# A change to a kernel

A Trainium2 kernel in Tile. Each change is traced through the code before it is run; then its result is given, and at the end why.

## The inputs

From the reference program:

~~~python
D_MODEL = 2048
BATCH = 1
SEQ = 256
DEPTH = 2
MIX_WIDTH = D_MODEL
HEAD_DIM = 128
Q_BLOCK = 128
SB_WIDTH = MIX_WIDTH // 2
SB_HEADS = SB_WIDTH // HEAD_DIM
SC_WIDTH = MIX_WIDTH - SB_WIDTH
SC_GROUPS = SC_WIDTH // HEAD_DIM
CONV_WIDTH = 3
CHUNK = 128
SG_WIDTH = MIX_WIDTH // 2
SG_GROUP_DIM = 128
SG_GROUPS = SG_WIDTH // SG_GROUP_DIM
FOX_WIDTH = MIX_WIDTH - SG_WIDTH
FOX_HEADS = FOX_WIDTH // HEAD_DIM
IN_AB = 3 * SB_WIDTH + 3 * SC_WIDTH
IN_CD = 2 * SG_WIDTH + 3 * FOX_WIDTH + FOX_HEADS
D_FF = 5632
EPS = 1e-6
kernel_name = "hybrid_stickbreak_shortconv_chunkgmlp_fox_block"
_drawn_inputs = setup_inputs
def setup_inputs(seed: int = 0) -> dict:
    key = jax.random.key(seed)
    ks = iter(jax.random.split(key, 32))
    f32 = jnp.float32
    def w(shape, fan_in):
        return jax.random.normal(next(ks), shape, f32) * (fan_in ** -0.5)
    def gain(n):
        return 1.0 + 0.02 * jax.random.normal(next(ks), (n,), f32)
    inp = {}
    inp["x"] = jax.random.normal(next(ks), (BATCH, SEQ, D_MODEL), f32)
    inp["l0_mix_norm_g"] = gain(D_MODEL)
    inp["l0_w_in"] = w((D_MODEL, IN_AB), D_MODEL)
    inp["l0_sc_conv_w"] = w((CONV_WIDTH, SC_WIDTH), CONV_WIDTH)
    inp["l0_w_out"] = w((MIX_WIDTH, D_MODEL), MIX_WIDTH)
    inp["l0_ffn_norm_g"] = gain(D_MODEL)
    inp["l0_ffn_up"] = w((D_MODEL, 2 * D_FF), D_MODEL)
    inp["l0_ffn_conv_w"] = w((CONV_WIDTH, 2 * D_FF), CONV_WIDTH)
    inp["l0_ffn_down"] = w((D_FF, D_MODEL), D_FF)
    inp["l1_mix_norm_g"] = gain(D_MODEL)
    inp["l1_w_in"] = w((D_MODEL, IN_CD), D_MODEL)
    inp["l1_fox_b_f"] = 1.0 + 0.5 * jax.random.normal(next(ks), (FOX_HEADS,), f32)
    inp["l1_sg_w"] = w((SG_GROUPS, CHUNK, CHUNK), CHUNK)
    inp["l1_sg_b"] = 1.0 + 0.1 * jax.random.normal(next(ks), (SG_GROUPS, CHUNK), f32)
    inp["l1_sg_norm_g"] = gain(SG_WIDTH)
    inp["l1_w_out"] = w((MIX_WIDTH, D_MODEL), MIX_WIDTH)
    inp["l1_ffn_norm_g"] = gain(D_MODEL)
    inp["l1_ffn_up"] = w((D_MODEL, 2 * D_FF), D_MODEL)
    inp["l1_ffn_conv_w"] = w((CONV_WIDTH, 2 * D_FF), CONV_WIDTH)
    inp["l1_ffn_down"] = w((D_FF, D_MODEL), D_FF)
    inp["final_norm_g"] = gain(D_MODEL)
    return inp
def setup_inputs(seed=0):
    import zlib
    import numpy as np
    out = dict(_drawn_inputs(seed))
    spreads = {}
    factors = {'l0_ffn_norm_g': 4.036,
     'l1_mix_norm_g': 4.796,
     'l1_sg_norm_g': 72.167,
     'l1_ffn_norm_g': 23.494,
     'final_norm_g': 23.655,
     'l1_sg_b': 2.948,
     'l1_fox_b_f': 2.993}
    for name, (base, spread) in spreads.items():
        noise = np.random.default_rng([zlib.crc32(name.encode()), seed]).standard_normal(out[name].shape)
        drawn = base * np.exp(spread * noise) if base else spread * noise
        out[name] = __import__('jax').numpy.asarray(drawn.astype(out[name].dtype))
    for name, factor in factors.items():
        out[name] = (out[name] * factor).astype(out[name].dtype)
    return out
~~~

## The kernel

This version passes the check below.

~~~python
import math
from collections import deque
from contextlib import ExitStack
import concourse.bass as bass
import concourse.tile as tile
from concourse import mybir
from concourse._compat import with_exitstack
F32 = mybir.dt.float32
F32R = mybir.dt.float32r
BF16 = mybir.dt.bfloat16
AF = mybir.ActivationFunctionType
ALU = mybir.AluOpType
AX = mybir.AxisListType
P = 128
T = 256
D = 2048
KD = D // P
DFF = 5632
HD = 128
NEG = -3.0e38
EPS = 1e-6
QSCALE = HD ** -0.5
GELU_C = math.sqrt(2.0 / math.pi)
RAW_BUFS = 5
HI_BUFS = 4
LO_BUFS = 4
ACT_BUFS = 18
T1_BUFS = 20
T2_BUFS = 4
MM_BUFS = 5
AT_BUFS = 3
HP = 400
START = [("x", 0), ("w", 0), ("x", 1), ("w", 1), ("x", 2), ("w", 2), ("x", 3), ("w", 3)]
@with_exitstack
def trunk(
    ctx: ExitStack,
    tc: tile.TileContext,
    x,
    l0_mix_norm_g,
    l0_w_in,
    l0_sc_conv_w,
    l0_w_out,
    l0_ffn_norm_g,
    l0_ffn_up,
    l0_ffn_conv_w,
    l0_ffn_down,
    l1_mix_norm_g,
    l1_w_in,
    l1_fox_b_f,
    l1_sg_w,
    l1_sg_b,
    l1_sg_norm_g,
    l1_w_out,
    l1_ffn_norm_g,
    l1_ffn_up,
    l1_ffn_conv_w,
    l1_ffn_down,
    final_norm_g,
    out,
):
    nc = tc.nc
    cp = ctx.enter_context(tc.tile_pool(name="cp", bufs=1))
    rawp = ctx.enter_context(tc.tile_pool(name="rawp", bufs=RAW_BUFS))
    hip = ctx.enter_context(tc.tile_pool(name="hip", bufs=HI_BUFS))
    lop = ctx.enter_context(tc.tile_pool(name="lop", bufs=LO_BUFS))
    actp = ctx.enter_context(tc.tile_pool(name="actp", bufs=ACT_BUFS))
    t1p = ctx.enter_context(tc.tile_pool(name="t1p", bufs=T1_BUFS))
    t2p = ctx.enter_context(tc.tile_pool(name="t2p", bufs=T2_BUFS))
    smp = ctx.enter_context(tc.tile_pool(name="smp", bufs=8))
    mmp = ctx.enter_context(tc.tile_pool(name="mmp", bufs=MM_BUFS, space=bass.MemoryType.PSUM))
    atp = ctx.enter_context(tc.tile_pool(name="atp", bufs=AT_BUFS, space=bass.MemoryType.PSUM))
    uid = [0]
    def nm(s):
        uid[0] += 1
        return f"{s}_{uid[0]}"
    def t1(s="t"):
        return t1p.tile([P, T], F32, tag="t1", name=nm(s))
    def t2(s="u"):
        return t2p.tile([P, 768], F32, tag="t2", name=nm(s))
    def at(s="at"):
        return atp.tile([P, 512], F32, tag="at", name=nm(s))
    def small(w=1):
        return smp.tile([P, 8], F32, tag="sm", name=nm("sm"))[:, :w]
    ident = cp.tile([P, P], F32, name="ident")
    nc.gpsimd.memset(ident, 1.0)
    nc.gpsimd.affine_select(out=ident, in_=ident, pattern=[[-1, P]], compare_op=ALU.is_equal,
                            fill=0.0, base=0, channel_multiplier=1)
    ones = cp.tile([P, P], F32, name="ones")
    nc.gpsimd.memset(ones, 1.0)
    nc.scalar.activation(small(2), ones[:, :2], AF.Sqrt)
    nones = cp.tile([P, P], F32, name="nones")
    nc.gpsimd.memset(nones, -1.0)
    ntri = cp.tile([P, P], F32, name="ntri")
    nc.gpsimd.affine_select(out=ntri, in_=nones, pattern=[[-1, P]], compare_op=ALU.is_ge,
                            fill=0.0, base=0, channel_multiplier=1)
    ntri_r = cp.tile([P, P], F32R, name="ntri_r")
    nc.vector.tensor_copy(ntri_r, ntri)
    nones_r = cp.tile([P, P], F32R, name="nones_r")
    nc.vector.tensor_copy(nones_r, nones)
    idb = cp.tile([P, P], BF16, name="idb")
    nc.vector.tensor_copy(idb, ident)
    m01 = cp.tile([P, P], F32, name="m01")
    nc.gpsimd.affine_select(out=m01, in_=ones, pattern=[[1, P]], compare_op=ALU.is_gt,
                            fill=0.0, base=0, channel_multiplier=-1)
    zb = cp.tile([P, P], BF16, name="zb")
    nc.gpsimd.memset(zb, 0.0)
    sb_neg = cp.tile([P, P], BF16, name="sb_neg")
    nc.gpsimd.affine_select(out=sb_neg, in_=zb, pattern=[[1, P]], compare_op=ALU.is_gt,
                            fill=NEG, base=0, channel_multiplier=-1)
    fx_neg = cp.tile([P, P], BF16, name="fx_neg")
    nc.gpsimd.affine_select(out=fx_neg, in_=zb, pattern=[[-1, P]], compare_op=ALU.is_ge,
                            fill=NEG, base=0, channel_multiplier=1)
    g0row = cp.tile([KD, P], F32, name="g0row")
    nc.scalar.dma_start(g0row, l0_mix_norm_g.rearrange("(r p) -> r p", p=P))
    NV = 4 * KD + 8 + 24
    vrow = cp.tile([NV, P], F32, name="vrow")
    g0 = cp.tile([P, KD], F32, name="g0")
    vec = cp.tile([P, NV], F32, name="vec")
    def gcol(i, kt):
        if i == 0:
            return g0[:, kt:kt + 1]
        return vec[:, (i - 1) * KD + kt:(i - 1) * KD + kt + 1]
    def sgn(g):
        return vec[:, 4 * KD + g:4 * KD + g + 1]
    def scw(k, g):
        c = 4 * KD + 8 + k * 8 + g
        return vec[:, c:c + 1]
    waiting, active, limit = deque(), [], [1]
    def tick():
        while waiting and len(active) < limit[0]:
            active.append(waiting.popleft())
        for t in list(active):
            if next(t, 0) == 0:
                active.remove(t)
    def drain():
        while waiting or active:
            tick()
    def rsqrt_of(dst, ss, scale, mk):
        v = mk()
        nc.vector.tensor_scalar(out=v, in0=ss, scalar1=scale[0], scalar2=scale[1], op0=ALU.mult, op1=ALU.add)
        s = mk()
        nc.scalar.activation(s, v, AF.Sqrt)
        r = mk()
        nc.vector.reciprocal(r, s)
        nc.vector.tensor_mul(s, r, r)
        nc.vector.tensor_mul(s, s, v)
        nc.vector.tensor_scalar(out=s, in0=s, scalar1=-0.5, scalar2=1.5, op0=ALU.mult, op1=ALU.add)
        nc.vector.tensor_mul(dst, r, s)
    res = [[cp.tile([P, 512], F32, tag=f"res{b}{g}", name=f"res{b}{g}") for g in range(4)] for b in range(2)]
    sst = cp.tile([P, 2, 4], F32, name="sst")
    rstd = cp.tile([P, T], F32, name="rstd")
    rtok = cp.tile([P, 2], F32, name="rtok")
    xg = [None] * KD
    def squares(g):
        for b in range(2):
            junk = actp.tile([P, 512], F32, tag="act", name=nm("junk"))
            nc.scalar.activation(junk, res[b][g], AF.Square, accum_out=sst[:, b, g:g + 1])
    def make_xg(src, kt, i):
        xg[kt] = cp.tile([P, 2, T], F32R, tag=f"xg{kt}", name=nm("xg"))
        nc.scalar.activation(xg[kt][:, 0, :], src, AF.Copy, scale=gcol(i, kt))
        nc.vector.scalar_tensor_tensor(out=xg[kt][:, 1, :], in0=src, scalar=gcol(i, kt),
                                       in1=xg[kt][:, 0, :].bitcast(F32), op0=ALU.mult, op1=ALU.subtract)
    def to_features(g, i):
        for n in range(4):
            px = at("px")
            for b in range(2):
                nc.tensor.transpose(px[:, b * P:(b + 1) * P], res[b][g][:, n * P:(n + 1) * P], ident)
            make_xg(px[:, :T], g * 4 + n, i)
    def norm_task(delay):
        for _ in range(delay):
            yield 1
        ss = small(2)
        nc.vector.tensor_reduce(out=ss, in_=sst, axis=AX.X, op=ALU.add)
        rsqrt_of(rtok, ss, (1.0 / D, EPS), lambda: small(2))
        yield 1
        ps = at("ss")
        for b in range(2):
            d = t1("dg")[:, :P]
            nc.vector.tensor_scalar(out=d, in0=ident, scalar1=rtok[:, b:b + 1], scalar2=None, op0=ALU.mult)
            nc.tensor.matmul(ps[:, b * P:(b + 1) * P], lhsT=ones, rhs=d, start=(b == 0), stop=True,
                             skip_group_check=True)
        nc.scalar.copy(rstd, ps[:, :T])
        yield 1
    def load(w, r0, col0, halves=False):
        raw = rawp.tile([P, 4, 512], F32, tag="raw", name=nm("raw"))
        src = w[r0:r0 + 512, col0:col0 + 512].rearrange("(k p) n -> p k n", p=P)
        if halves:
            step = 1 if halves == 2 else 2
            for k in range(0, 4, step):
                nc.sync.dma_start(raw[:, k:k + step], src[:, k:k + step])
        else:
            nc.sync.dma_start(raw, src)
        return raw
    def split(rawv, shape=(2, 512), parts=1):
        hi = hip.tile([P, *shape], F32R, tag="hi", name=nm("hi"))
        lo = lop.tile([P, *shape], F32R, tag="lo", name=nm("lo"))
        step = shape[0] // parts
        for i in range(0, shape[0], step):
            c = slice(i, i + step)
            nc.scalar.copy(hi[:, c], rawv[:, c])
            nc.vector.tensor_tensor(out=lo[:, c], in0=rawv[:, c], in1=hi[:, c].bitcast(F32), op=ALU.subtract)
        return hi, lo
    def mm2(ps, hi, lo, a, start, stop):
        nc.tensor.matmul(ps, lhsT=hi, rhs=a.rearrange("p s t -> p (s t)"), start=start, stop=False)
        nc.tensor.matmul(ps[:, :T], lhsT=lo, rhs=a[:, 0, :], start=False, stop=stop)
    def new_ps():
        return mmp.tile([P, 512], F32, tag="mm", name=nm("mm"))
    early = []
    def gemm(w, row0, col0, acts, order=None, pre=None):
        nj = len(acts) // 4
        order = order or list(range(nj))
        pss = [new_ps() for _ in range(4)]
        for j in order:
            if pre and j == 0:
                pre(0)
            by_row = pre is not None and j < 3
            raw = early[j] if pre else load(w, row0 + j * 512, col0)
            for h in range(2):
                if by_row:
                    hi, lo = split(raw[:, 2 * h:2 * h + 2, :], parts=2 if j == 0 else 1)
                    ns, ks = range(4), range(2)
                else:
                    hi, lo = split(raw[:, :, h * 256:(h + 1) * 256], (4, 256))
                    ns, ks = range(2), range(4)
                for n in ns:
                    for k in ks:
                        m, kt = (n, j * 4 + 2 * h + k) if by_row else (2 * h + n, j * 4 + k)
                        mm2(pss[m], hi[:, k, n * P:(n + 1) * P], lo[:, k, n * P:(n + 1) * P],
                            acts[kt], kt == order[0] * 4, kt == order[-1] * 4 + 3)
                tick()
                if pre and h == 0 and j < 3:
                    pre(j + 1)
        return pss
    def gemm_tok(w, row0, col0, acts, order=None):
        pss = [new_ps() for _ in range(2)]
        order = order or list(range(len(acts) // 4))
        for j in order:
            raw = load(w, row0 + j * 512, col0)
            for h in range(2):
                hi, lo = split(raw[:, 2 * h:2 * h + 2, :])
                for k in range(2):
                    kt = j * 4 + h * 2 + k
                    first, last = kt == order[0] * 4, kt == order[-1] * 4 + 3
                    for b in range(2):
                        ah = acts[kt][:, 0, b * P:(b + 1) * P]
                        al = acts[kt][:, 1, b * P:(b + 1) * P]
                        nc.tensor.matmul(pss[b], lhsT=ah, rhs=hi[:, k, :], start=first, stop=False)
                        nc.tensor.matmul(pss[b], lhsT=ah, rhs=lo[:, k, :], start=False, stop=False)
                        nc.tensor.matmul(pss[b], lhsT=al, rhs=hi[:, k, :], start=False, stop=last)
                tick()
        return pss
    def tokens_of(w, col0):
        outs = []
        for b, ps in enumerate(gemm_tok(w, 0, col0, xg)):
            y = actp.tile([P, 512], F32, tag="act", name=nm("vt"))
            nc.scalar.activation(y, ps, AF.Copy, scale=rtok[:, b:b + 1])
            outs.append(y)
        return outs
    def split_act(src):
        a = actp.tile([P, 2, T], F32R, tag="act", name=nm("act"))
        nc.scalar.copy(a[:, 0, :], src)
        nc.vector.tensor_tensor(out=a[:, 1, :], in0=src, in1=a[:, 0, :].bitcast(F32), op=ALU.subtract)
        return a
    def evac(ps, scale=None):
        y = t1("y")
        with tc.high_priority(offset=HP):
            nc.scalar.copy(y, ps[:, T:])
            nc.vector.tensor_tensor(out=y, in0=ps[:, :T], in1=y, op=ALU.add)
        if scale is None:
            nc.vector.tensor_mul(y, y, rstd)
        else:
            nc.vector.scalar_tensor_tensor(out=y, in0=y, scalar=scale, in1=rstd, op0=ALU.mult, op1=ALU.mult)
        return y
    def proj(w, col0, scale=None, pre=None):
        return [evac(ps, scale) for ps in gemm(w, 0, col0, xg, pre=pre)]
    def conv3(y, wc):
        a = t1("cv")
        nc.scalar.activation(a, y, AF.Copy, scale=wc(2))
        nc.vector.scalar_tensor_tensor(out=a[:, 1:], in0=y[:, :T - 1], scalar=wc(1), in1=a[:, 1:],
                                       op0=ALU.mult, op1=ALU.add)
        nc.vector.scalar_tensor_tensor(out=a[:, 2:], in0=y[:, :T - 2], scalar=wc(0), in1=a[:, 2:],
                                       op0=ALU.mult, op1=ALU.add)
        return a
    def add_res(w, row0, acts, done=None, order=None):
        for g in range(4):
            pss = gemm_tok(w, row0, g * 512, acts, order)
            with tc.high_priority(offset=HP):
                for b in range(2):
                    nc.vector.tensor_add(res[b][g], pss[b], res[b][g])
            if done:
                done(g)
    def to_norm(i):
        def done(g):
            squares(g)
            to_features(g, i)
        return done
    def attend(pA, pB, v, h):
        po = at("po")
        nc.tensor.matmul(po[:, :T], lhsT=v[0][:, h * P:(h + 1) * P], rhs=pA, start=True, stop=False)
        nc.tensor.matmul(po[:, P:T], lhsT=v[1][:, h * P:(h + 1) * P], rhs=pB, start=False, stop=True)
        a = actp.tile([P, 2, T], F32R, tag="act", name=nm("act"))
        nc.scalar.copy(a[:, 0, :], po[:, :T])
        nc.vector.tensor_tensor(out=a[:, 1, :], in0=po[:, :T], in1=a[:, 0, :].bitcast(F32), op=ALU.subtract)
        return a
    mm = nc.tensor.matmul
    def stick(dst, idx, qs, ks, v, h0):
        zA, zB = at("zA"), at("zB")
        A = zA.rearrange("p (h t) -> p h t", h=2)
        B = zB[:, :T].rearrange("p (h t) -> p h t", h=2)
        zB = zB[:, :T]
        flags = dict(skip_group_check=True)
        for i in range(2):
            mm(A[:, i, :], lhsT=ks[h0 + i][:, :P], rhs=qs[h0 + i], start=(i == 0), stop=True, **flags)
            mm(B[:, i, :], lhsT=ks[h0 + i][:, P:T], rhs=qs[h0 + i][:, P:T], start=(i == 0), stop=True, **flags)
        e, sp = t2("e"), t2("sp")
        mask = m01.unsqueeze(1).to_broadcast([P, 2, P])
        for z, c in ((zA, slice(0, 512)), (zB, slice(512, 768))):
            nc.scalar.activation(e[:, c], z, AF.Abs)
            nc.scalar.activation(e[:, c], e[:, c], AF.Exp, scale=-1.0)
            nc.scalar.activation(e[:, c], e[:, c], AF.Ln, bias=ones[:, 0:1])
            nc.vector.scalar_tensor_tensor(out=sp[:, c], in0=z, scalar=0.0, in1=e[:, c], op0=ALU.max, op1=ALU.add)
        spA = sp[:, :512].rearrange("p (h t) -> p h t", h=2)
        spB = sp[:, 512:].rearrange("p (h t) -> p h t", h=2)
        nc.vector.tensor_mul(spA[:, :, :P], spA[:, :, :P], mask)
        nc.vector.tensor_mul(spB, spB, mask)
        parts = []
        for c in (slice(0, 512), slice(512, 768)):
            hi = actp.tile([P, 512], F32R, tag="act", name=nm("sh"))[:, :c.stop - c.start]
            lo = actp.tile([P, 512], F32R, tag="act", name=nm("sl"))[:, :c.stop - c.start]
            nc.scalar.copy(hi, sp[:, c])
            nc.vector.tensor_tensor(out=lo, in0=sp[:, c], in1=hi.bitcast(F32), op=ALU.subtract)
            parts.append((hi, lo))
        yield 1
        yield 1
        yield 1
        yield 1
        for x_ in parts[0]:
            mm(zA, lhsT=ntri_r, rhs=x_, start=False, stop=False, **flags)
        for x_ in parts[1]:
            mm(A[:, :, P:], lhsT=nones_r, rhs=x_, start=False, stop=False, **flags)
            mm(zB, lhsT=ntri_r, rhs=x_, start=False, stop=False, **flags)
        for i in range(2):
            mm(A[:, i, :P], lhsT=idb, rhs=sb_neg, start=False, stop=True, **flags)
            mm(B[:, i, :], lhsT=idb, rhs=sb_neg, start=False, stop=True, **flags)
        nc.scalar.activation(e[:, :512], zA, AF.Exp)
        nc.scalar.activation(e[:, 512:], zB, AF.Exp)
        yield 1
        yield 1
        for i in range(2):
            dst[idx + i] = attend(e[:, i * T:(i + 1) * T], e[:, 512 + i * P:512 + (i + 1) * P], v, h0 + i)
            yield 1
    xr = x.rearrange("(b p) d -> p b d", p=P)
    for what, j in START:
        if what == "w":
            early.append(load(l0_w_in, j * 512, 0, 2 if j == 0 else j < 3))
            continue
        for b in range(2):
            nc.sync.dma_start(res[b][j], xr[:, b, j * 512:(j + 1) * 512])
    def bring_x(j):
        if j == 0:
            pv = at("pv")
            nc.tensor.transpose(pv[:, :KD], g0row, ident[:KD, :KD])
            nc.vector.tensor_copy(g0, pv[:, :KD])
        to_features(j, 0)
        squares(j)
        if j == 3:
            active.append(norm_task(1))
    def vectors():
        for i, g in enumerate([l0_ffn_norm_g, l1_mix_norm_g, l1_ffn_norm_g, final_norm_g]):
            nc.scalar.dma_start(vrow[i * KD:(i + 1) * KD, :], g.rearrange("(r p) -> r p", p=P))
        nc.scalar.dma_start(vrow[4 * KD:4 * KD + 8, :], l1_sg_norm_g.rearrange("(r p) -> r p", p=P))
        nc.scalar.dma_start(vrow[4 * KD + 8:NV, :], l0_sc_conv_w.rearrange("k (r p) -> (k r) p", p=P))
        yield 1
        yield 1
        yield 1
        pv = at("pv")
        nc.tensor.transpose(pv[:, :NV], vrow, ident[:NV, :NV])
        nc.vector.tensor_copy(vec, pv[:, :NV])
    mix = [None] * KD
    for g in range(2):
        qs = proj(l0_w_in, g * 512, QSCALE, pre=bring_x if g == 0 else None)
        if g == 0:
            waiting.append(vectors())
        ks = proj(l0_w_in, 1024 + g * 512)
        v = tokens_of(l0_w_in, 2048 + g * 512)
        if g == 0:
            nc.scalar.activation(small(2), rstd[:, :2], AF.Ln)
        for h in (0, 2):
            waiting.append(stick(mix, g * 4 + h, qs, ks, v, h))
    for g in range(2):
        gc = proj(l0_w_in, 4096 + g * 512)
        hin = proj(l0_w_in, 5120 + g * 512)
        cvs = []
        for n in range(4):
            nc.vector.tensor_mul(hin[n], hin[n], gc[n])
            cvs.append(conv3(hin[n], lambda k: scw(k, g * 4 + n)))
        gb = proj(l0_w_in, 3072 + g * 512)
        for n in range(4):
            nc.vector.tensor_mul(cvs[n], cvs[n], gb[n])
            mix[8 + g * 4 + n] = split_act(cvs[n])
    drain()
    add_res(l0_w_out, 0, mix, to_norm(1))
    active.append(norm_task(3))
    NF = DFF // P
    def conv_weights(cw, conv_w):
        rows = []
        for k in range(3):
            row = t1p.tile([P, T], F32, tag="t1", name=nm("cwr"))[:2 * NF, :P]
            nc.scalar.dma_start(row, conv_w[k].rearrange("(r p) -> r p", p=P))
            rows.append(row)
        yield 1
        yield 1
        for k in range(3):
            pt = at("cwt")
            nc.tensor.transpose(pt[:, :2 * NF], rows[k], ident[:2 * NF, :2 * NF])
            nc.scalar.copy(cw[:, k, :], pt[:, :2 * NF])
    def ffn(w_up, conv_w, w_down, done, before=lambda: None):
        cw = cp.tile([P, 3, 2 * NF], F32, tag="cw", name=nm("cw"))
        active.append(conv_weights(cw, conv_w))
        mid = {}
        def up(gi):
            sg = []
            for n, y in enumerate(proj(w_up, gi * 512)):
                c = gi * 4 + n
                a = conv3(y, lambda k: cw[:, k, c:c + 1])
                nc.scalar.activation(a, a, AF.Silu)
                sg.append(a)
            for n, y in enumerate(proj(w_up, DFF + gi * 512)):
                c = gi * 4 + n
                a = conv3(y, lambda k: cw[:, k, NF + c:NF + c + 1])
                nc.vector.tensor_mul(a, a, sg[n])
                mid[c] = split_act(a)
        chunks = [[0, 1], [2, 3], [4, 5], [6, 7], [8, 9, 10]]
        def down(ci):
            ch = chunks[ci]
            k0 = ch[0] * 4
            add_res(w_down, k0 * P, [mid[k0 + i] for i in range(4 * len(ch))],
                    done if ci == len(chunks) - 1 else None)
        for ci, ch in enumerate(chunks):
            for i, gi in enumerate(ch):
                up(gi)
                if ci > 0 and i == 1:
                    if ci == len(chunks) - 1:
                        before()
                    down(ci - 1)
        down(len(chunks) - 1)
    wT = cp.tile([P, 8, P], F32, tag="wT", name="wT")
    sgb = cp.tile([P, 8, P], F32, tag="sgb", name="sgb")
    fb = cp.tile([8, 1], F32, name="fb")
    late = {}
    limit[0] = 2
    def bring_gates():
        fraw = rawp.tile([P, 4, 512], F32, tag="raw", name="fraw")
        fr = fraw.rearrange("p a (b c) -> p (a b) c", c=P)
        nc.vector.tensor_scalar(out=fr, in0=rstd[:, :P].unsqueeze(1).to_broadcast([P, KD, P]), scalar1=0.0,
                                scalar2=None, op0=ALU.mult)
        nc.scalar.dma_start(fr[:, :, :8], l1_w_in[:, 5120:5128].rearrange("(k p) n -> p k n", p=P))
        nc.scalar.dma_start(fb, l1_fox_b_f.rearrange("(p o) -> p o", o=1))
        late["fr"] = fr
    ffn(l0_ffn_up, l0_ffn_conv_w, l0_ffn_down, to_norm(2), bring_gates)
    active.append(norm_task(3))
    def gate_weights():
        sgw = rawp.tile([P, 4, 512], F32, tag="raw", name="sgw")
        sgr = sgw.rearrange("p a b -> p (a b)")
        nc.vector.tensor_copy(sgr[:, :8], rstd[:, :8])
        nc.scalar.dma_start(sgr[:, :1024].rearrange("p (g s) -> p g s", g=8), l1_sg_w.rearrange("g t s -> t g s"))
        nc.scalar.dma_start(sgb, bass.AP(tensor=l1_sg_b.tensor, offset=l1_sg_b.offset,
                                         ap=[[0, P], [P, 8], [1, P]]))
        yield 1
        yield 1
        for g4 in range(2):
            pt = at("wt")
            for g in range(4):
                nc.tensor.transpose(pt[:, g * P:(g + 1) * P], sgr[:, (g4 * 4 + g) * P:(g4 * 4 + g + 1) * P], ident)
            w4 = wT[:, g4 * 4:g4 * 4 + 4, :]
            nc.scalar.copy(w4, pt.rearrange("p (g t) -> p g t", g=4))
            nc.gpsimd.affine_select(out=w4, in_=w4, pattern=[[0, 4], [1, P]], compare_op=ALU.is_ge,
                                    fill=0.0, base=0, channel_multiplier=-1)
            yield 1
    Lc = cp.tile([P, T], F32R, name="Lc")
    Rc = cp.tile([P, T], F32R, name="Rc")
    hsel = cp.tile([P, 8], F32, name="hsel")
    def forget():
        fr = late["fr"]
        for _ in range(8):
            yield 1
        pf = at("pf")
        for j in range(2):
            hl = hip.tile([P, 8, P], F32R, tag="hi", name=nm("fw"))
            fj = fr[:, j * 8:(j + 1) * 8, :]
            nc.scalar.copy(hl, fj)
            nc.vector.tensor_tensor(out=hl[:, :, 32:40], in0=fj[:, :, :8], in1=hl[:, :, :8].bitcast(F32),
                                    op=ALU.subtract)
            for k in range(8):
                kt = j * 8 + k
                nc.tensor.matmul(pf, lhsT=hl[:, k, :], rhs=xg[kt].rearrange("p s t -> p (s t)"),
                                 start=(kt == 0), stop=(kt == KD - 1))
            yield 1
        ft = t1("ft")[:8, :]
        nc.scalar.copy(ft, pf[32:40, :T])
        nc.vector.tensor_tensor(out=ft, in0=pf[:8, T:], in1=ft, op=ALU.add)
        nc.vector.tensor_tensor(out=ft, in0=pf[:8, :T], in1=ft, op=ALU.add)
        nc.vector.tensor_tensor(out=ft, in0=ft, in1=rstd[:8, :], op=ALU.mult)
        nc.vector.tensor_scalar(out=ft, in0=ft, scalar1=fb, scalar2=None, op0=ALU.add)
        fe = t1("fe")[:8, :]
        nc.scalar.activation(small(2), rstd[:, :2], AF.Ln)
        nc.scalar.activation(fe, ft, AF.Abs)
        nc.scalar.activation(fe, fe, AF.Exp, scale=-1.0)
        nc.scalar.activation(fe, fe, AF.Ln, bias=ones[:8, 0:1])
        nc.vector.scalar_tensor_tensor(out=ft, in0=ft, scalar=0.0, in1=fe, op0=ALU.min, op1=ALU.subtract)
        nc.gpsimd.memset(fe, 0.0)
        cT = t1("cT")[:8, :]
        nc.vector.tensor_tensor_scan(out=cT, data0=ft, data1=fe, initial=0.0, op0=ALU.add, op1=ALU.add)
        nc.gpsimd.memset(Lc.bitcast(F32), 1.0)
        nc.gpsimd.memset(Rc.bitcast(F32), 1.0)
        nc.scalar.copy(Lc[0:8, :], cT)
        ch = Lc[0:8, :].bitcast(F32)
        nc.vector.tensor_tensor(out=Lc[32:40, :], in0=cT, in1=ch, op=ALU.subtract)
        nc.scalar.activation(Rc[64:72, :], cT, AF.Copy, scale=-1.0)
        nc.vector.tensor_tensor(out=Rc[96:104, :], in0=ch, in1=cT, op=ALU.subtract)
        nc.vector.tensor_add(hsel, ident[:, 0:8], ident[:, 32:40])
        nc.vector.tensor_add(hsel, hsel, ident[:, 64:72])
        nc.vector.tensor_add(hsel, hsel, ident[:, 96:104])
    def fox(dst, idx, hh, qT, kT, v, h):
        L = t1p.tile([P, T], F32R, tag="t1", name=nm("L"))
        nc.scalar.activation(L, Lc.bitcast(F32), AF.Copy, scale=hsel[:, hh:hh + 1])
        yield 1
        s = at("s")
        A, B = s[:, 0:T], s[:, T:384]
        mm(A, lhsT=qT[:, P:T], rhs=kT, start=True, stop=False, skip_group_check=True)
        mm(B, lhsT=qT[:, :P], rhs=kT[:, :P], start=False, stop=False, skip_group_check=True)
        mm(A, lhsT=L[:, P:T], rhs=Rc, start=False, stop=False, skip_group_check=True)
        mm(B, lhsT=L[:, :P], rhs=Rc[:, :P], start=False, stop=False, skip_group_check=True)
        mm(A[:, P:T], lhsT=idb, rhs=fx_neg, start=False, stop=True, skip_group_check=True)
        mm(B, lhsT=idb, rhs=fx_neg, start=False, stop=True, skip_group_check=True)
        m = small(2)
        nc.vector.tensor_reduce(out=m[:, 0:1], in_=A, axis=AX.X, op=ALU.max)
        nc.vector.tensor_reduce(out=m[:, 1:2], in_=B, axis=AX.X, op=ALU.max)
        nm_ = small(2)
        nc.vector.tensor_scalar(out=nm_, in0=m, scalar1=-1.0, scalar2=None, op0=ALU.mult)
        p = t2("p")[:, :384]
        rs = small(2)
        nc.scalar.activation(p[:, :T], A, AF.Exp, bias=nm_[:, 0:1], accum_out=rs[:, 0:1])
        nc.scalar.activation(p[:, T:384], B, AF.Exp, bias=nm_[:, 1:2], accum_out=rs[:, 1:2])
        ri = small(2)
        nc.vector.reciprocal(ri, rs)
        nc.vector.tensor_scalar(out=p[:, :T], in0=p[:, :T], scalar1=ri[:, 0:1], scalar2=None, op0=ALU.mult)
        nc.vector.tensor_scalar(out=p[:, T:384], in0=p[:, T:384], scalar1=ri[:, 1:2], scalar2=None, op0=ALU.mult)
        yield 1
        yield 1
        yield 1
        pt = at("ptr")
        nc.tensor.transpose(pt[:, :P], p[:, T:384], ident)
        nc.tensor.transpose(pt[:, P:T], p[:, :P], ident)
        nc.tensor.transpose(pt[:, T:384], p[:, P:T], ident)
        pT = t2("pT")[:, :384]
        nc.vector.tensor_copy(pT, pt[:, :384])
        yield 1
        dst[idx] = attend(pT[:, :T], pT[:, T:384], v, h)
    def gelu2(y, a):
        nc.scalar.activation(a, y, AF.Square)
        nc.vector.tensor_scalar(out=a, in0=a, scalar1=0.044715, scalar2=1.0, op0=ALU.mult, op1=ALU.add)
        nc.vector.tensor_mul(a, a, y)
        nc.scalar.activation(a, a, AF.Tanh, scale=GELU_C)
        nc.vector.scalar_tensor_tensor(out=a, in0=a, scalar=1.0, in1=y, op0=ALU.add, op1=ALU.mult)
    mix = [None] * KD
    active.append(gate_weights())
    active.append(forget())
    vtok = {}
    mv = cp.tile([P, 2, 2], F32, name="mv")
    lr = cp.tile([P, 2], F32, name="lr")
    st = cp.tile([P, 2, 2, 6], F32, name="st")
    def vnorm():
        for b in range(2):
            nc.vector.bn_aggr(out=mv[:, b, :], in_=st[:, b])
        rsqrt_of(lr, mv[:, :, 1], (1.0, 4.0 * EPS), lambda: small(2))
        for b in range(2):
            for g in range(2):
                nc.vector.tensor_scalar(out=vtok[b, g], in0=vtok[b, g], scalar1=mv[:, b, 0:1],
                                        scalar2=lr[:, b:b + 1], op0=ALU.subtract, op1=ALU.mult)
    for g in range(2):
        qs = proj(l1_w_in, 2048 + g * 512, QSCALE)
        ks = proj(l1_w_in, 3072 + g * 512)
        v = tokens_of(l1_w_in, 4096 + g * 512)
        for h in range(4):
            waiting.append(fox(mix, 8 + g * 4 + h, g * 4 + h, qs[h], ks[h], v, h))
    for g in range(2):
        vs = tokens_of(l1_w_in, 1024 + g * 512)
        for b in range(2):
            o = actp.tile([P, 512], F32, tag="act", name=nm("gv"))
            vtok[b, g] = o
            gelu2(vs[b], o)
            nc.vector.bn_stats(out=st[:, b, g, :], in_=o)
    vnorm()
    for g in range(2):
        us = proj(l1_w_in, g * 512)
        for n in range(4):
            c = g * 4 + n
            gu = t1("gu")
            gelu2(us[n], gu)
            def mixer(c=c, gu=gu):
                pm = at("pm")
                for b in range(2):
                    nc.tensor.matmul(pm[:, b * P:(b + 1) * P], lhsT=vtok[b, c // 4][:, c % 4 * P:(c % 4 + 1) * P], rhs=wT[:, c, :],
                                     start=(b == 0), stop=True, skip_group_check=True)
                y = t1("cy")
                for b in range(2):
                    nc.vector.scalar_tensor_tensor(out=y[:, b * P:(b + 1) * P], in0=pm[:, b * P:(b + 1) * P],
                                                   scalar=sgn(c), in1=sgb[:, c, :], op0=ALU.mult, op1=ALU.add)
                nc.vector.scalar_tensor_tensor(out=y, in0=y, scalar=0.5, in1=gu, op0=ALU.mult, op1=ALU.mult)
                return split_act(y)
            mix[c] = mixer()
    drain()
    add_res(l1_w_out, 0, mix, to_norm(3), [2, 3, 0, 1])
    active.append(norm_task(3))
    gfin = []
    def bring_final_gain():
        for i, tag in enumerate(("wT", "sgb")):
            t = cp.tile([P, 8, P], F32, tag=tag, name=nm("gfin"))
            t = t.rearrange("p a b -> p (a b)")
            nc.scalar.dma_start(t, bass.AP(tensor=final_norm_g.tensor, offset=final_norm_g.offset + i * 1024,
                                           ap=[[0, P], [1, 1024]]))
            gfin.append(t)
    def final(g):
        if g == 2:
            nc.scalar.activation(small(2), sst[:, 0, :2], AF.Sqrt)
        squares(g)
        for b in range(2):
            nc.vector.tensor_mul(res[b][g], res[b][g], gfin[g // 2][:, g % 2 * 512:(g % 2 + 1) * 512])
    ffn(l1_ffn_up, l1_ffn_conv_w, l1_ffn_down, final, bring_final_gain)
    ss = small(2)
    nc.vector.tensor_reduce(out=ss, in_=sst, axis=AX.X, op=ALU.add)
    rt = small(2)
    rsqrt_of(rt, ss, (1.0 / D, EPS), lambda: small(2))
    outr = out.rearrange("(b p) d -> p b d", p=P)
    for g in range(4):
        for b in range(2):
            r = res[b][g]
            if b == 0:
                nc.vector.tensor_scalar(out=r, in0=r, scalar1=rt[:, b:b + 1], scalar2=None, op0=ALU.mult)
            else:
                nc.scalar.activation(r, r, AF.Copy, scale=rt[:, b:b + 1])
            (nc.sync if b == 0 else nc.scalar).dma_start(outr[:, b, g * 512:(g + 1) * 512], r)
_INS = [
    "x", "l0_mix_norm_g", "l0_w_in", "l0_sc_conv_w", "l0_w_out", "l0_ffn_norm_g", "l0_ffn_up",
    "l0_ffn_conv_w", "l0_ffn_down", "l1_mix_norm_g", "l1_w_in", "l1_fox_b_f", "l1_sg_w", "l1_sg_b",
    "l1_sg_norm_g", "l1_w_out", "l1_ffn_norm_g", "l1_ffn_up", "l1_ffn_conv_w", "l1_ffn_down",
    "final_norm_g",
]
def kernel(**inputs):
    import numpy as _np
    import concourse.bacc as _bacc
    from concourse.bass_utils import run_bass_kernel_spmd as _run
    nc = _bacc.Bacc("TRN2", target_bir_lowering=False, num_devices=1)
    arrays, args = {}, []
    for name in _INS:
        a = _np.ascontiguousarray(inputs[name])
        if name == "x":
            a = a.reshape(T, D)
        arrays[f"in_{name}_dram"] = a
        args.append(nc.dram_tensor(f"in_{name}_dram", a.shape, mybir.dt.from_np(a.dtype), kind="ExternalInput").ap())
    args.append(nc.dram_tensor("out_0_dram", (T, D), F32, kind="ExternalOutput").ap())
    with tile.TileContext(nc, schedule_with_timeline_sim=True) as tc:
        trunk(tc, *args)
    r = _run(nc, [arrays], core_ids=[0])
    return r.results[0]["out_0_dram"].reshape(1, T, D)
~~~

## The check

Each version is built for the chip and then run in the instruction-level simulator with its race detector on. The run must end, and the outputs must be finite and agree with the reference within bounds. A version can fail by a data race, a semaphore race, a deadlock, NaN or inf, wrong values, a read of memory that it has not written, or a refusal by the build. The simulator fills memory that was never written with NaN and refuses most reads of bytes that still belong to an earlier tile. Tile gives a tile its slot at its first write; tiles of one tag take their slots in the order in which the code first writes them, while other ready work may be reordered; a deadlock over slots is found when the kernel is built.

## Change 1, to the kernel above

~~~diff
--- before.py
+++ after.py
@@ -30,7 +30,6 @@
 MM_BUFS = 5
 AT_BUFS = 3
 HP = 400
-START = [("x", 0), ("w", 0), ("x", 1), ("w", 1), ("x", 2), ("w", 2), ("x", 3), ("w", 3)]
 @with_exitstack
 def trunk(
     ctx: ExitStack,
@@ -111,7 +110,6 @@
     nc.gpsimd.affine_select(out=fx_neg, in_=zb, pattern=[[-1, P]], compare_op=ALU.is_ge,
                             fill=NEG, base=0, channel_multiplier=1)
     g0row = cp.tile([KD, P], F32, name="g0row")
-    nc.scalar.dma_start(g0row, l0_mix_norm_g.rearrange("(r p) -> r p", p=P))
     NV = 4 * KD + 8 + 24
     vrow = cp.tile([NV, P], F32, name="vrow")
     g0 = cp.tile([P, KD], F32, name="g0")
@@ -146,13 +144,14 @@
         nc.vector.tensor_mul(s, s, v)
         nc.vector.tensor_scalar(out=s, in0=s, scalar1=-0.5, scalar2=1.5, op0=ALU.mult, op1=ALU.add)
         nc.vector.tensor_mul(dst, r, s)
-    res = [[cp.tile([P, 512], F32, tag=f"res{b}{g}", name=f"res{b}{g}") for g in range(4)] for b in range(2)]
+    rest = [cp.tile([P, 2, 512], F32, tag=f"res{g}", name=f"res{g}") for g in range(4)]
+    res = [[rest[g][:, b, :] for g in range(4)] for b in range(2)]
     sst = cp.tile([P, 2, 4], F32, name="sst")
     rstd = cp.tile([P, T], F32, name="rstd")
     rtok = cp.tile([P, 2], F32, name="rtok")
     xg = [None] * KD
-    def squares(g):
-        for b in range(2):
+    def squares(g, blocks=(0, 1)):
+        for b in blocks:
             junk = actp.tile([P, 512], F32, tag="act", name=nm("junk"))
             nc.scalar.activation(junk, res[b][g], AF.Square, accum_out=sst[:, b, g:g + 1])
     def make_xg(src, kt, i):
@@ -160,12 +159,19 @@
         nc.scalar.activation(xg[kt][:, 0, :], src, AF.Copy, scale=gcol(i, kt))
         nc.vector.scalar_tensor_tensor(out=xg[kt][:, 1, :], in0=src, scalar=gcol(i, kt),
                                        in1=xg[kt][:, 0, :].bitcast(F32), op0=ALU.mult, op1=ALU.subtract)
+    def transposed(g):
+        pieces = []
+        for n in range(4):
+            if n % 2 == 0:
+                px = at("px")
+            piece = px[:, n % 2 * T:(n % 2 + 1) * T]
+            for b in range(2):
+                nc.tensor.transpose(piece[:, b * P:(b + 1) * P], res[b][g][:, n * P:(n + 1) * P], ident)
+            pieces.append(piece)
+        return pieces
     def to_features(g, i):
-        for n in range(4):
-            px = at("px")
-            for b in range(2):
-                nc.tensor.transpose(px[:, b * P:(b + 1) * P], res[b][g][:, n * P:(n + 1) * P], ident)
-            make_xg(px[:, :T], g * 4 + n, i)
+        for n, piece in enumerate(transposed(g)):
+            make_xg(piece, g * 4 + n, i)
     def norm_task(delay):
         for _ in range(delay):
             yield 1
@@ -181,15 +187,11 @@
                              skip_group_check=True)
         nc.scalar.copy(rstd, ps[:, :T])
         yield 1
-    def load(w, r0, col0, halves=False):
+    def load(w, r0, col0, pieces=((0, 4),), eng=None):
         raw = rawp.tile([P, 4, 512], F32, tag="raw", name=nm("raw"))
         src = w[r0:r0 + 512, col0:col0 + 512].rearrange("(k p) n -> p k n", p=P)
-        if halves:
-            step = 1 if halves == 2 else 2
-            for k in range(0, 4, step):
-                nc.sync.dma_start(raw[:, k:k + step], src[:, k:k + step])
-        else:
-            nc.sync.dma_start(raw, src)
+        for k0, k1 in pieces:
+            (eng or nc.sync).dma_start(raw[:, k0:k1], src[:, k0:k1])
         return raw
     def split(rawv, shape=(2, 512), parts=1):
         hi = hip.tile([P, *shape], F32R, tag="hi", name=nm("hi"))
@@ -205,19 +207,37 @@
         nc.tensor.matmul(ps[:, :T], lhsT=lo, rhs=a[:, 0, :], start=False, stop=stop)
     def new_ps():
         return mmp.tile([P, 512], F32, tag="mm", name=nm("mm"))
-    early = []
+    def first_rows(pss, raw, pre):
+        pieces = transposed(0)
+        for k in range(4):
+            make_xg(pieces[k], k, 0)
+            if k % 2 == 0:
+                hi = hip.tile([P, 2, 512], F32R, tag="hi", name=nm("hi"))
+                lo = lop.tile([P, 2, 512], F32R, tag="lo", name=nm("lo"))
+            h, l = hi[:, k % 2], lo[:, k % 2]
+            nc.scalar.copy(h, raw[:, k])
+            nc.vector.tensor_tensor(out=l, in0=raw[:, k], in1=h.bitcast(F32), op=ALU.subtract)
+            for n in range(4):
+                nc.tensor.matmul(pss[n], lhsT=h[:, n * P:(n + 1) * P], rhs=xg[k].rearrange("p s t -> p (s t)"),
+                                 start=(k == 0), stop=False)
+            for n in range(4):
+                nc.tensor.matmul(pss[n][:, :T], lhsT=l[:, n * P:(n + 1) * P], rhs=xg[k][:, 0, :],
+                                 start=False, stop=False)
+            if k == 1:
+                pre(1)
     def gemm(w, row0, col0, acts, order=None, pre=None):
         nj = len(acts) // 4
         order = order or list(range(nj))
         pss = [new_ps() for _ in range(4)]
         for j in order:
             if pre and j == 0:
-                pre(0)
+                first_rows(pss, early[0], pre)
+                continue
             by_row = pre is not None and j < 3
             raw = early[j] if pre else load(w, row0 + j * 512, col0)
             for h in range(2):
                 if by_row:
-                    hi, lo = split(raw[:, 2 * h:2 * h + 2, :], parts=2 if j == 0 else 1)
+                    hi, lo = split(raw[:, 2 * h:2 * h + 2, :])
                     ns, ks = range(4), range(2)
                 else:
                     hi, lo = split(raw[:, :, h * 256:(h + 1) * 256], (4, 256))
@@ -249,6 +269,20 @@
                         nc.tensor.matmul(pss[b], lhsT=al, rhs=hi[:, k, :], start=False, stop=last)
                 tick()
         return pss
+    def gemm_by_block(w, row0, col0, acts, done):
+        parts = []
+        for j in range(len(acts) // 4):
+            raw = load(w, row0 + j * 512, col0)
+            parts += [split(raw[:, 2 * h:2 * h + 2, :]) for h in range(2)]
+        for b in range(2):
+            ps = new_ps()
+            for kt, act in enumerate(acts):
+                hi, lo = (t[:, kt % 2, :] for t in parts[kt // 2])
+                ah, al = (act[:, s_, b * P:(b + 1) * P] for s_ in range(2))
+                nc.tensor.matmul(ps, lhsT=ah, rhs=hi, start=(kt == 0), stop=False)
+                nc.tensor.matmul(ps, lhsT=ah, rhs=lo, start=False, stop=False)
+                nc.tensor.matmul(ps, lhsT=al, rhs=hi, start=False, stop=(kt == len(acts) - 1))
+            done(b, ps)
     def tokens_of(w, col0):
         outs = []
         for b, ps in enumerate(gemm_tok(w, 0, col0, xg)):
@@ -281,8 +315,11 @@
         nc.vector.scalar_tensor_tensor(out=a[:, 2:], in0=y[:, :T - 2], scalar=wc(0), in1=a[:, 2:],
                                        op0=ALU.mult, op1=ALU.add)
         return a
-    def add_res(w, row0, acts, done=None, order=None):
+    def add_res(w, row0, acts, done=None, order=None, tail=None):
         for g in range(4):
+            if tail and g == 3:
+                gemm_by_block(w, row0, g * 512, acts, tail)
+                return
             pss = gemm_tok(w, row0, g * 512, acts, order)
             with tc.high_priority(offset=HP):
                 for b in range(2):
@@ -350,22 +387,27 @@
             dst[idx + i] = attend(e[:, i * T:(i + 1) * T], e[:, 512 + i * P:512 + (i + 1) * P], v, h0 + i)
             yield 1
     xr = x.rearrange("(b p) d -> p b d", p=P)
-    for what, j in START:
-        if what == "w":
-            early.append(load(l0_w_in, j * 512, 0, 2 if j == 0 else j < 3))
-            continue
-        for b in range(2):
-            nc.sync.dma_start(res[b][j], xr[:, b, j * 512:(j + 1) * 512])
+    nc.scalar.dma_start(g0row, l0_mix_norm_g.rearrange("(r p) -> r p", p=P))
+    early = [load(l0_w_in, 0, 0, ((0, 1), (1, 2), (2, 4)), nc.scalar)]
+    for j in range(4):
+        nc.sync.dma_start(rest[j], xr[:, :, j * 512:(j + 1) * 512])
+        if j:
+            early.append(load(l0_w_in, j * 512, 0, ((0, 2), (2, 4)) if j < 3 else ((0, 4),)))
+    pv0 = at("pv")
+    nc.tensor.transpose(pv0[:, :KD], g0row, ident[:KD, :KD])
+    nc.vector.tensor_copy(g0, pv0[:, :KD])
+    def row_sums():
+        yield 1
+        for g in range(4):
+            squares(g)
+            yield 1
+        yield from norm_task(0)
     def bring_x(j):
-        if j == 0:
-            pv = at("pv")
-            nc.tensor.transpose(pv[:, :KD], g0row, ident[:KD, :KD])
-            nc.vector.tensor_copy(g0, pv[:, :KD])
         to_features(j, 0)
-        squares(j)
-        if j == 3:
-            active.append(norm_task(1))
+        if j == 1:
+            active.append(row_sums())
     def vectors():
+        nc.vector.tensor_copy(vrow, rstd[:NV, :P])
         for i, g in enumerate([l0_ffn_norm_g, l1_mix_norm_g, l1_ffn_norm_g, final_norm_g]):
             nc.scalar.dma_start(vrow[i * KD:(i + 1) * KD, :], g.rearrange("(r p) -> r p", p=P))
         nc.scalar.dma_start(vrow[4 * KD:4 * KD + 8, :], l1_sg_norm_g.rearrange("(r p) -> r p", p=P))
@@ -414,7 +456,7 @@
             pt = at("cwt")
             nc.tensor.transpose(pt[:, :2 * NF], rows[k], ident[:2 * NF, :2 * NF])
             nc.scalar.copy(cw[:, k, :], pt[:, :2 * NF])
-    def ffn(w_up, conv_w, w_down, done, before=lambda: None):
+    def ffn(w_up, conv_w, w_down, done, before=lambda: None, tail=None):
         cw = cp.tile([P, 3, 2 * NF], F32, tag="cw", name=nm("cw"))
         active.append(conv_weights(cw, conv_w))
         mid = {}
@@ -430,16 +472,17 @@
                 a = conv3(y, lambda k: cw[:, k, NF + c:NF + c + 1])
                 nc.vector.tensor_mul(a, a, sg[n])
                 mid[c] = split_act(a)
-        chunks = [[0, 1], [2, 3], [4, 5], [6, 7], [8, 9, 10]]
+        chunks = [[0, 1], [2, 3], [4, 5], [6, 7, 8], [9, 10]] if tail else [[0, 1], [2, 3], [4, 5], [6, 7], [8, 9, 10]]
         def down(ci):
             ch = chunks[ci]
             k0 = ch[0] * 4
+            last = ci == len(chunks) - 1
             add_res(w_down, k0 * P, [mid[k0 + i] for i in range(4 * len(ch))],
-                    done if ci == len(chunks) - 1 else None)
+                    done if last else None, tail=tail if last else None)
         for ci, ch in enumerate(chunks):
             for i, gi in enumerate(ch):
                 up(gi)
-                if ci > 0 and i == 1:
+                if ci > 0 and i == (0 if len(chunks[ci - 1]) > 2 else 1):
                     if ci == len(chunks) - 1:
                         before()
                     down(ci - 1)
@@ -455,6 +498,7 @@
         nc.vector.tensor_scalar(out=fr, in0=rstd[:, :P].unsqueeze(1).to_broadcast([P, KD, P]), scalar1=0.0,
                                 scalar2=None, op0=ALU.mult)
         nc.scalar.dma_start(fr[:, :, :8], l1_w_in[:, 5120:5128].rearrange("(k p) n -> p k n", p=P))
+        nc.vector.tensor_copy(fb, rstd[:8, :1])
         nc.scalar.dma_start(fb, l1_fox_b_f.rearrange("(p o) -> p o", o=1))
         late["fr"] = fr
     ffn(l0_ffn_up, l0_ffn_conv_w, l0_ffn_down, to_norm(2), bring_gates)
@@ -463,6 +507,7 @@
         sgw = rawp.tile([P, 4, 512], F32, tag="raw", name="sgw")
         sgr = sgw.rearrange("p a b -> p (a b)")
         nc.vector.tensor_copy(sgr[:, :8], rstd[:, :8])
+        nc.vector.tensor_copy(sgb[:, 0, :8], rstd[:, :8])
         nc.scalar.dma_start(sgr[:, :1024].rearrange("p (g s) -> p g s", g=8), l1_sg_w.rearrange("g t s -> t g s"))
         nc.scalar.dma_start(sgb, bass.AP(tensor=l1_sg_b.tensor, offset=l1_sg_b.offset,
                                          ap=[[0, P], [P, 8], [1, P]]))
@@ -621,26 +666,40 @@
             nc.scalar.dma_start(t, bass.AP(tensor=final_norm_g.tensor, offset=final_norm_g.offset + i * 1024,
                                            ap=[[0, P], [1, 1024]]))
             gfin.append(t)
+    part = cp.tile([P, 2], F32, name="part")
+    def gained(g, b):
+        nc.vector.tensor_mul(res[b][g], res[b][g], gfin[g // 2][:, g % 2 * 512:(g % 2 + 1) * 512])
     def final(g):
-        if g == 2:
+        if g == 1:
             nc.scalar.activation(small(2), sst[:, 0, :2], AF.Sqrt)
         squares(g)
         for b in range(2):
-            nc.vector.tensor_mul(res[b][g], res[b][g], gfin[g // 2][:, g % 2 * 512:(g % 2 + 1) * 512])
-    ffn(l1_ffn_up, l1_ffn_conv_w, l1_ffn_down, final, bring_final_gain)
-    ss = small(2)
-    nc.vector.tensor_reduce(out=ss, in_=sst, axis=AX.X, op=ALU.add)
-    rt = small(2)
-    rsqrt_of(rt, ss, (1.0 / D, EPS), lambda: small(2))
+            gained(g, b)
+        if g == 2:
+            nc.vector.tensor_reduce(out=part, in_=sst[:, :, :3], axis=AX.X, op=ALU.add)
+            nc.vector.tensor_scalar(out=part, in0=part, scalar1=1.0 / D, scalar2=EPS, op0=ALU.mult, op1=ALU.add)
     outr = out.rearrange("(b p) d -> p b d", p=P)
-    for g in range(4):
-        for b in range(2):
-            r = res[b][g]
-            if b == 0:
-                nc.vector.tensor_scalar(out=r, in0=r, scalar1=rt[:, b:b + 1], scalar2=None, op0=ALU.mult)
-            else:
-                nc.scalar.activation(r, r, AF.Copy, scale=rt[:, b:b + 1])
-            (nc.sync if b == 0 else nc.scalar).dma_start(outr[:, b, g * 512:(g + 1) * 512], r)
+    def leave(b, ps):
+        with tc.high_priority(offset=HP):
+            nc.vector.tensor_add(res[b][3], ps, res[b][3])
+            squares(3, (b,))
+            gained(3, b)
+            v, s, r, q = (small() for _ in range(4))
+            nc.vector.scalar_tensor_tensor(out=v, in0=sst[:, b, 3:4], scalar=1.0 / D, in1=part[:, b:b + 1],
+                                           op0=ALU.mult, op1=ALU.add)
+            nc.scalar.activation(s, v, AF.Sqrt)
+            nc.vector.reciprocal(r, s)
+            nc.vector.scalar_tensor_tensor(out=q, in0=r, scalar=v, in1=r, op0=ALU.mult, op1=ALU.mult)
+            nc.vector.tensor_scalar(out=q, in0=q, scalar1=-0.5, scalar2=1.5, op0=ALU.mult, op1=ALU.add)
+            nc.vector.tensor_mul(q, q, r)
+            for g in range(4):
+                y = res[b][g]
+                if g == 1:
+                    nc.scalar.activation(y, y, AF.Copy, scale=q)
+                else:
+                    nc.vector.tensor_scalar(out=y, in0=y, scalar1=q, scalar2=None, op0=ALU.mult)
+                (nc.scalar if g == 1 else nc.sync).dma_start(outr[:, b, g * 512:(g + 1) * 512], y)
+    ffn(l1_ffn_up, l1_ffn_conv_w, l1_ffn_down, final, bring_final_gain, leave)
 _INS = [
     "x", "l0_mix_norm_g", "l0_w_in", "l0_sc_conv_w", "l0_w_out", "l0_ffn_norm_g", "l0_ffn_up",
     "l0_ffn_conv_w", "l0_ffn_down", "l1_mix_norm_g", "l1_w_in", "l1_fox_b_f", "l1_sg_w", "l1_sg_b",
~~~

### Trace

1. Hunks in order.
 - `START` is removed, and the `g0row` DMA moves down next to the loads.
 - `res` becomes views of four `rest[g]` tiles `[P, 2, 512]`. `squares` takes `blocks`.
 - `transposed(g)` packs two feature tiles into each "at" bank.
 - `load` takes `pieces` and `eng`.
 - `first_rows` replaces `gemm`'s j=0 trip when `pre` is set, and ends in `continue`.
 - `gemm_by_block` and `tail` are added, touching tags "hi", "lo" and "mm".
 - Startup: `early[0]` is loaded from the scalar queue, `pv0` is hoisted, and `row_sums` replaces the squares and `norm_task(1)` in `bring_x`.
 - Touch writes from `rstd` go into `vrow`, `fb` and `sgb`.
 - `ffn` chunks change when `tail` is set. `part`, `gained` and `leave` replace the final epilogue.

2. `rest` views. `res[b][g] = rest[g][:, b, :]` is `[P, 512]`, as before. The DMA `rest[j]` from `xr[:, :, j*512:(j+1)*512]` is `[128, 2, 512]` on both sides. Total bytes are unchanged: 4 × 4096 against 8 × 2048 per partition.

3. `transposed` on the "at" ring of 3. Does the nested `pre(1)` at k == 1 block? First-write order is pv0, px1, px2, px3, px4. px3 takes pv0's slot after the `g0` copy. px4 takes px1's slot after `make_xg` for k=0 and 1, which precedes `pre(1)`. px2 stays live for k=2 and 3. No cycle forms. Each px is 512 fp32, exactly one bank; the pieces sit at columns 0-255 and 256-511. Transposes, ACT reads and DVE reads of that bank belong to one tile, so they are ordered.

4. `first_rows` accumulation. `start=(k == 0)` fires once on each of the four `pss` banks, and no `stop` is set. Later trips in `gemm` test `kt == order[0] * 4`, i.e. kt == 0, which j=1..3 never reach; kt == 15 closes each group. The hi tile for k=0,1 and the one for k=2,3 are each written half by half before the matmuls that read that half. `early` is bound in `trunk` before `proj` is called, so the closure finds it.

5. `row_sums` timing. Question: is `rstd` written before the first `evac` reads it? In the code before the change, `bring_x(3)` appended `norm_task(1)` after the j=2, h=0 tick. The three remaining ticks were the delay, the `rtok` step and the `rstd` step, so the write landed on the last tick.

6. The new count. `bring_x(1)` appends `row_sums()` during `first_rows`, which is the j=0 trip. That trip ends in `continue`, so it reaches no `tick()`. Ticks left in this `gemm` are j=1,2,3 with h=0,1: six. `tick` makes one `next(t, 0)` per active task, so the generator is resumed six times.
 - Resume 1 (j=1, h=0): stops at the leading `yield 1`.
 - Resume 2 (j=1, h=1): `squares(0)`.
 - Resume 3 (j=2, h=0): `squares(1)`.
 - Resume 4 (j=2, h=1): `squares(2)`.
 - Resume 5 (j=3, h=0): `squares(3)`, then the yield in the loop.
 - Resume 6 (j=3, h=1): enters `norm_task(0)`; the delay loop is empty; reduces `sst`, fills `rtok`, yields.
 - Resume 7 would run the `ps` matmuls and `nc.scalar.copy(rstd, ps[:, :T])`.

7. Does a seventh resume come before the read? `proj` is `[evac(ps, scale) for ps in gemm(...)]`. After `gemm` returns, `evac` runs with `scale=QSCALE` and issues `scalar_tensor_tensor(out=y, in0=y, scalar=scale, in1=rstd, ...)`. Nothing between calls `tick`; the next call is in the `ks` projection's `gemm`. So all four `evac` reads of `rstd` are traced ahead of its first write.

8. Could another write of `rstd` save it? The tile comes from `cp.tile([P, T], F32, name="rstd")`, and the only write in the text is the copy in `norm_task`. No memset exists. Dependencies follow traced accesses, so the read cannot be made to wait for a later write; that write would instead be ordered after the read. Reordering by priority therefore cannot help. `vectors()`, which also reads `rstd`, is queued in `waiting` after this `proj`. With `limit` 1 it starts only once `row_sums` has left `active`, so that read comes after the write.

9. `gemm_by_block`. The last chunk is `[9, 10]`, giving 8 acts, 2 raw loads, 4 hi and 4 lo tiles: exactly `HI_BUFS` and `LO_BUFS`. All four are produced before the block loop, and their slots come from earlier matmuls that do not depend on them. One "mm" bank per block is used. `start` at kt 0 and `stop` at kt 7 are right.

10. Chunks with `tail`. Chunk 3 is `[6, 7, 8]`. After `up(9)`, 12 + 4 = 16 acts are live of 18, then `down(3)` runs at i == 0. At ci=3, `down(2)` runs at i=1 with 8 + 8 = 16. Layer 0 keeps the old list, whose earlier chunks all have length 2, so its trigger is still i == 1.

11. `leave`. `part` holds the sum of three columns over D plus EPS; v adds the fourth over D. q becomes r·(1.5 − 0.5·r²·v), the same Newton step as before. Four smalls per block make 8 of 8 slots. `final(1)` runs Sqrt on `sst[:, 0, :2]`, which earlier norms filled. The gains sit in `gfin`, brought before `down(3)`. The arithmetic is sound.

12. Weighing. One fault stands, and it is fixed by the trace rather than by timing: six ticks where the generator needs seven, so the first four `evac` calls take `rstd` from memory that nothing has written. It is met in the first projection. NaN in the values would be its consequence, and a builder refusal of a tile read before any write is a lesser possibility. The forecast is a read of unwritten memory.

Verdict before the run: it reads memory that it has not written, or goes out of bounds (chance of passing: 4 in 100).

### Result

The version read memory that it had not written, or went out of bounds.

~~~text
RuntimeError: Attempt to read data for sbuf tensor rstd_123 (id: 27) accessed memory that's uninitialized
~~~

## Trying a fix

Step 6 finds the fault behind the message about `rstd_123`: six ticks remain, but `row_sums` writes `rstd` on resume 7, after all four `evac` reads. The repair can save one resume. Its leading `yield 1` only waits, so dropping that line keeps the spread squares and one reduction per resume.

~~~diff
--- before.py
+++ after.py
@@ -398,5 +398,4 @@
     nc.vector.tensor_copy(g0, pv0[:, :KD])
     def row_sums():
-        yield 1
         for g in range(4):
             squares(g)
~~~

The resumes now give `squares(0)` to `squares(3)`, then `rtok`, then the copy into `rstd` on the sixth tick, before `gemm` returns. All four `rest` loads are traced before the first square, and `sst` is full at the reduction. Each square moves one tick earlier; `junk` still rotates over 18 "act" slots, and the "ss" bank follows released "px" banks. The remaining risk is a second fault in `gemm_by_block` or `leave`, which the first run may never have reached. Chance of passing: 88 in 100.

The patched version passed the check.

The pass confirms that saving one resume puts the `rstd` copy ahead of its first readers in the simulator; the patched version was not run on a chip. The patch cures the fault and adds no ordering beyond the needed one. It gives up only the one-tick delay before `squares(0)`, and no spare tick is left. By the same count, merging two `squares` calls into one resume would serve too (not run). `gemm_by_block` and `leave` ran, but no run tested them alone.

## Why change 1 failed

The check fails this read of memory that the version has not written: here `rstd` must be written in traced order before `evac` reads it. Before the change, `norm_task(1)` had exactly the ticks it needed ahead of the first `evac`.

A chip would be harmed too (not run): the same program scales the first four `qs` tiles by whatever SBUF held, because the later write cannot come before these reads.

The trace in hindsight. Steps 5 to 8 decided it, step 6 above all, and its count holds, as does step 5's for the kernel before the change. So do the 4 hi and 4 lo tiles of step 9, the 16 live acts of step 10 and the 8 smalls of step 11. The result settles that the unwritten read itself is reported, so the NaN that step 12 named as a consequence and the builder refusal that it kept as a lesser possibility did not come first. No second fault showed. The patched version supports the closings of steps 3, 4, 9, 10 and 11 in the simulator only.

To carry over. When a change moves work into a generator that is advanced by `tick()`, or lets a trip skip its ticks with `continue`, count the resumes needed to reach each write against the ticks traced before the first read of that tile.
